# A change to a kernel

A Trainium2 kernel in raw Bass. Each change is traced through the code before it is run; then its result is given, and at the end why.

## The inputs

From the reference program:

~~~python
D_MODEL = 1024
BATCH = 1
SEQ = 256
DEPTH = 2
CHUNK = 64
D_MIX = D_MODEL
D_SSM = D_MIX // 2
SSM_GROUP_DIM = 16
SSM_GROUPS = D_SSM // SSM_GROUP_DIM
SSM_STATE = 64
D_ATTN = D_MIX - D_SSM
HEAD_DIM = 64
N_HEADS = D_ATTN // HEAD_DIM
N_KV_HEADS = 2
GQA_GROUP = N_HEADS // N_KV_HEADS
WINDOW = 128
WINDOW_CHUNKS = WINDOW // CHUNK
D_IN = D_SSM + D_ATTN + 2 * N_KV_HEADS * HEAD_DIM
D_FF = 2816
N_EXPERTS = 8
TOP_K = 2
D_FF_EXPERT = 3584
MOE_BLOCK = 128
N_DENSE = (DEPTH + 1) // 2
N_MOE = DEPTH // 2
RMS_EPS = 1e-6
NEG_INF = -1e30
kernel_name = "hybrid_s5_swa_sink_moe_adaln_trunk"
~~~

The reference program's inputs, by name, type and shape:

~~~text
x: float32 [1, 256, 1024]
c: float32 [1, 1024]
norm_mix_g: float32 [2, 1024]
norm_ffn_g: float32 [2, 1024]
w_ada: float32 [2, 1024, 6144]
b_ada: float32 [2, 6144]
w_in: float32 [2, 1024, 1280]
ssm_lam_re: float32 [2, 32, 64]
ssm_lam_im: float32 [2, 32, 64]
ssm_b_re: float32 [2, 32, 64, 16]
ssm_b_im: float32 [2, 32, 64, 16]
ssm_c_re: float32 [2, 32, 16, 64]
ssm_c_im: float32 [2, 32, 16, 64]
ssm_d: float32 [2, 512]
ssm_log_step: float32 [2, 32]
ssm_w_glu: float32 [2, 512, 512]
attn_sinks: float32 [2, 8]
out_norm_ssm_g: float32 [2, 512]
out_norm_attn_g: float32 [2, 512]
w_out: float32 [2, 1024, 1024]
ffn_w_gate: float32 [1, 1024, 2816]
ffn_w_up: float32 [1, 1024, 2816]
ffn_w_down: float32 [1, 2816, 1024]
moe_w_router: float32 [1, 1024, 8]
moe_w_gate: float32 [1, 8, 1024, 3584]
moe_w_up: float32 [1, 8, 1024, 3584]
moe_w_down: float32 [1, 8, 3584, 1024]
final_norm_g: float32 [1024]
~~~

## The kernel

This version passes the check below. Parts that the changes do not touch are left out, as marked.

~~~python
import math
from contextlib import ExitStack
import concourse.bass as bass
from concourse import mybir
F32 = mybir.dt.float32
F32R = mybir.dt.float32r
I32 = mybir.dt.int32
ALU = mybir.AluOpType
ACT = mybir.ActivationFunctionType
AX = mybir.AxisListType.X
P = 128
D = 1024
KC = D // P
T = 256
TT = T // P
DEPTH = 2
# ... lines 17 to 21 left out
HPK = HEADS // KVH
# ... lines 23 to 25 left out
FT = D_FF // P
E, F_E = 8, 3584
FE_T = F_E // P
FG = F_E // 512
CAP = P
JOBS = E * (T // CAP)
# ... lines 32 to 37 left out
SLOTS = 7
UNIT = 1024
SPLITS = 4
# ... lines 41 to 48 left out
N_PRM = _at
# ... lines 50 to 54 left out
N_CST = _at
SH_M, SC_M, G_M, SH_F, SC_F, G_F = range(6)
def build(nc, x, small, prm, bc, cst, w_ada, b_ada, w_in, w_glu, w_out, w_gate, w_up, w_down,
          moe_gate, moe_up, moe_down, final_g, out):
    with ExitStack() as ctx:
        sem = lambda name: ctx.enter_context(nc.semaphore(name))
        at = [(nc.sbuf_base + 63) // 64 * 64]
        def place(name, shape, dt=F32, offset=None):
            size = 4
            for n in shape[1:]:
                size *= n
            if offset is None:
                offset = at[0]
                at[0] += (size + 63) // 64 * 64
            return nc.alloc_sbuf_tensor_at(name, shape, dt, offset=offset)
# ... lines 70 to 73 left out
        ring = place("ring", [P, SLOTS, 2048])
# ... lines 75 to 77 left out
        xs = place("xs", [P, TT, D])
        xn = place("xn", [P, TT, D])
        r_hT = region(8192)
        hT = place("hT", [P, KC, T], offset=r_hT)
        gate_m = place("gate_m", [P, D])
        gate_f = place("gate_f", [P, D])
        k_st = place("k_st", [P, N_CST])
        prms = place("prms", [P, DEPTH, N_PRM])
# ... lines 86 to 89 left out
        gate_f1 = place("gate_f1", [P, D], offset=r_wide)
# ... lines 91 to 129 left out
        hT_hi = place("hT_hi", [P, KC, T], F32R, offset=r_blk + FT * T * 4)
        hT_lo = place("hT_lo", [P, KC, T], F32R, offset=r_hT)
        sil = place("sil", [P, 2 * T], offset=r_blk + FT * T * 4 + 8192)
        w_hi = [place(f"w_hi{i}", [P, UNIT], F32R, offset=r_split + 8192 * i) for i in range(SPLITS)]
        w_lo = [place(f"w_lo{i}", [P, UNIT], F32R, offset=r_split + 8192 * i + 4096) for i in range(SPLITS)]
# ... lines 135 to 141 left out
        e_sil = place("e_sil", [P, 512], offset=r_tab + 59392)
        sel = place("sel", [P, TT, CAP], offset=r_tab + 61440)
        selT = place("selT", [P, TT, P], offset=r_tab + 62464)
        r_acc = region(8192)
# ... lines 146 to 152 stand in the diff
        idx = place("idx", [P, TT, 8], mybir.dt.uint32)
        idx_f = place("idx_f", [P, TT, 8])
        g1 = place("g1", [P, TT])
        g2 = place("g2", [P, TT])
        oh1 = place("oh1", [P, TT, E])
        oh2 = place("oh2", [P, TT, E])
        chosen = place("chosen", [P, TT, JOBS + 1])
        rank = place("rank", [P, TT, JOBS + 1])
        gate_of = place("gate_of", [P, TT, JOBS + 1])
# ... lines 162 to 164 left out
        ps = ctx.enter_context(nc.psum_tensor("ps", [P, 8, 512], F32))
# ... lines 166 to 170 left out
        def const(name):
            a, b = CST[name]
            return k_st[:, a:b]
# ... lines 174 to 181 left out
        loaded = [sem(f"slot{i}_loaded") for i in range(SLOTS)]
        c_in, small_in, x_in, bc_in, gbias_in, fg_in, stored = (
            sem(n) for n in ("c_in", "small_in", "x_in", "bc_in", "gbias_in", "fg_in", "stored"))
        c_silu, c_spread = sem("c_silu"), sem("c_spread")
        mod_psum, mod_taken, mod_summed, mod_mix, mod_ffn = (
            sem(n) for n in ("mod_psum", "mod_taken", "mod_summed", "mod_mix", "mod_ffn"))
        x_updated, squares, variance, deviation, normed = (
            sem(n) for n in ("x_updated", "squares", "variance", "deviation", "normed"))
        turned, hT_dve, hT_act = sem("turned"), sem("hT_dve"), sem("hT_act")
        projected, proj_out = sem("projected"), sem("proj_out")
        sv_step, sv_angle, sv_trig, sv_ready = (sem(n) for n in ("sv_step", "sv_angle", "sv_trig", "sv_ready"))
        table0, table0_sin, table0_cos, table1 = (sem(n) for n in ("table0", "table0_sin", "table0_cos", "table1"))
        matrices, bu_psum, bu_used, scanned, rotated = (
            sem(n) for n in ("matrices", "bu_psum", "bu_used", "scanned", "rotated"))
        y_psum, y_skip, y_gelu = sem("y_psum"), sem("y_skip"), sem("y_gelu")
        glu_psum, glu_sig, ssm_sq, attn_sq, ss_psum = (
            sem(n) for n in ("glu_psum", "glu_sig", "ssm_sq", "attn_sq", "ss_psum"))
        kz_zero = sem("kz_zero")
        scores, shifted, exps, probs, probs_T, pT_act, pv_psum = (
            sem(n) for n in ("scores", "shifted", "exps", "probs", "probs_T", "pT_act", "pv_psum"))
        head_var, head_dev, head_ready = sem("head_var"), sem("head_dev"), sem("head_ready")
        out_psum, hT_high, hT_split, gu_silu, gu_out, down_psum = (
            sem(n) for n in ("out_psum", "hT_high", "hT_split", "gu_silu", "gu_out", "down_psum"))
        logits, diff, diff_e, picked, rank_psum, routed = (
            sem(n) for n in ("logits", "diff", "diff_e", "picked", "rank_psum", "routed"))
        e_high, e_low, e_free = sem("e_high"), sem("e_low"), sem("e_free")
        e_silu, e_prod, e_turned, eT_high, eT_ready = (
            sem(n) for n in ("e_silu", "e_prod", "e_turned", "eT_high", "eT_ready"))
        sel_made, sel_turned, selT_ready, gathered, hg_mod, hg_high, hg_ready = (
            sem(n) for n in ("sel_made", "sel_turned", "selT_ready", "gathered", "hg_mod", "hg_high", "hg_ready"))
        zeroed, y_out, scattered, added = sem("zeroed"), sem("y_out"), sem("scattered"), sem("added")
        dve_step, dve_job, act_step, pool_step = (
            sem(n) for n in ("dve_step", "dve_job", "act_step", "pool_step"))
        def chain(eng, s):
            done = [0]
            def link(ins):
                done[0] += 1
                ins.then_inc(s, 1)
                eng.wait_ge(s, done[0])
# ... lines 221 to 224 left out
        ON_DVE = [(0, cg) for cg in range(5, 12)] + [(1, cg) for cg in range(12)]
        MODS = [(0, cg) for cg in range(12)] + [(1, cg) for cg in range(12)]
        def of_dve(l, cg):
            return KC - 2 if l == 0 and cg < 10 else KC
        def stream_mod(l, cg):
            for half in range(2):
                if (l, cg) in ON_DVE and (half == 0 or of_dve(l, cg) == KC):
                    used = (mod_summed, ON_DVE.index((l, cg)) + 1)
                else:
                    used = (mod_psum, MODS.index((l, cg)) + 1)
                stream.append((cols(w_ada[l], 4 * half, 4, 512 * cg, 512), (4, 512), used))
# ... lines 236 to 245 left out
        at_mod, at_in, at_glu, at_out, at_gu, at_down = {}, {}, {}, {}, {}, {}
        for l in range(DEPTH):
# ... lines 248 to 263 left out
            if l == 0:
                for g in range(GG):
                    at_gu[g] = len(stream)
                    for i, w in enumerate((w_gate, w_up)):
                        stream.append((cols(w[0], 0, KC, 256 * g, 256), (KC, 256), (e_low, 4 * g + 2 * i + 2)))
                    if g < GU_MODS:
                        stream_mod(*FFN_MODS[g])
                for n in range(GG):
                    at_down[n] = len(stream)
                    stream.append((cols(w_down[0], 2 * n, 2, 0, D), (2, D), (down_psum, n + 1 + n // (GG - 1))))
                    if n in DOWN_MODS:
                        stream_mod(*FFN_MODS[GU_MODS + DOWN_MODS.index(n)])
        U0 = 4 * GG
        base = len(stream)
        def slot(n, shape):
            return ring[:, n % SLOTS, :].rearrange("p (a b) -> p a b", a=shape[0])
        def chunk(eng, n):
            eng.wait_ge(loaded[n % SLOTS], 16 * (n // SLOTS + 1))
            return slot(n, stream[n][1])
        assert PER_JOB % SLOTS == 0 and UPJ % SPLITS == 0 and U0 % SPLITS == 0 and len(FFN_MODS) == GU_MODS + len(DOWN_MODS)
        turns = PER_JOB // SLOTS
        def loaded_by(job, k):
            return 16 * ((base + k) // SLOTS + 1) + 16 * turns * job
        block = ctx.enter_context(nc.Block())
# ... lines 288 to 295 stand in the diff
                    s, v = stream[n - SLOTS][2]
                    sp.wait_ge(s, v)
                sp.dma_start(slot(n, shape), src).then_inc(loaded[n % SLOTS], 16)
            for n in range(base):
                load(n)
                if n == 3:
                    sp.dma_start(xs[:], x[0].rearrange("(t p) d -> p t d", p=P)).then_inc(x_in, 16)
            def load_job(job, expert, first=False):
                def expert_cols(w, k0, kn, c0, cn):
                    return w[bass.ds(expert, 1)].rearrange("a (k p) n -> p (a k) n", p=P)[:, k0:k0 + kn, c0:c0 + cn]
                for k in range(PER_JOB):
                    if k < 4 * FG:
                        w = (moe_gate, moe_up)[k // 2 % 2][0]
                        src, shape = expert_cols(w, 4 * (k % 2), 4, 512 * (k // 4), 512), (4, 512)
                    else:
                        src, shape = expert_cols(moe_down[0], 2 * (k - 4 * FG), 2, 0, D), (2, D)
                    if first and k < SLOTS:
                        sp.wait_ge(*stream[base + k - SLOTS][2])
                    else:
                        sp.wait_ge(e_low, U0 + UPJ * job + 2 * (k - SLOTS + 1))
                    sp.dma_start(slot(base + k, shape), src).then_inc(loaded[(base + k) % SLOTS], 16)
# ... lines 317 to 319 left out
            sp.wait_ge(routed, 1)
# ... lines 321 to 326 left out
            for t in range(TT):
                sp.wait_ge(normed, 2 * 4 + t + 1)
                sp.dma_start(out[0, P * t:P * t + P, :], xn[:, t, :]).then_inc(stored, 16)
            sp.wait_ge(stored, 16 * TT)
# ... lines 331 to 354 left out
        def _(pool):
# ... lines 356 to 360 left out
            def load_gate(dst, src, s):
                pool.dma_start(dst[:], src.partition_broadcast(P)).then_inc(s, 16)
            def make_matrices(l):
                pool.wait_ge(bc_in, 16 * (l + 1))
                pool.wait_ge(small_in, 32)
# ... lines 366 to 391 left out
            def turn_back(l, j):
# ... lines 393 to 408 left out
                nc.gpsimd.tensor_tensor(im, im, st_t[j % 2][:], ALU.add).then_inc(rotated, 1)
# ... lines 410 to 420 left out
            pool.wait_ge(x_updated, 2)
# ... lines 422 to 424 left out
            pool.wait_ge(out_psum, 5)
            pool.wait_ge(mod_psum, 9)
# ... lines 427 to 435 left out
            pool.wait_ge(x_updated, 6)
            load_gate(gate_m, final_g, fg_in)
        @block.scalar
        def _(act):
            link = chain(act, act_step)
            A = nc.scalar.activation
            def norm(n):
                for t in range(TT):
                    act.wait_ge(x_updated, 2 * (n - 1) + t + 1) if n else act.wait_ge(x_in, 16)
                    if n == 2:
                        act.wait_ge(table1, 1)
                    A(xn[:, t, :], xs[:, t, :], ACT.Square, accum_out=sq_sum[:, t:t + 1]).then_inc(squares, 1)
                    act.wait_ge(variance, 2 * n + t + 1)
                    A(rstd[:, t:t + 1], rstd[:, t:t + 1], ACT.Sqrt).then_inc(deviation, 1)
            def modulate(n):
                which = n % 2
                act.wait_ge((mod_mix, mod_ffn)[which], n // 2 + 1)
                act.wait_ge(turned, 4 * (n + 1))
# ... lines 454 to 459 stand in the diff
            a, b = PRM["log_step"]
            A(sv["step"][:], prms[:, :, a:b], ACT.Exp).then_inc(sv_step, 1)
            act.wait_ge(sv_angle, 1)
# ... lines 463 to 466 left out
            for l in range(DEPTH):
# ... lines 468 to 473 left out
                for n, (kind, which) in enumerate(UNITS):
                    act.wait_ge(projected, 12 * l + n + 1)
                    if kind == "u":
                        nc.scalar.copy(uT[:, which, :], ps[:, 7, 0:T]).then_inc(proj_out, 1)
                    elif kind == "q":
                        nc.scalar.mul(qT[:, which, :], ps[:, 7, 0:T], HD ** -0.5).then_inc(proj_out, 1)
                    elif kind == "k":
                        act.wait_ge(kz_zero, l + 1)
                        link(nc.scalar.copy(kz[0:HD, 0, :], ps[0:HD, 7, 0:T]))
                        nc.scalar.copy(kz[HD:P, 1, :], ps[HD:P, 7, 0:T]).then_inc(proj_out, 1)
                    else:
                        nc.scalar.copy(vt[:, which, :], ps[:, 7, 0:P]).then_inc(proj_out, 1)
# ... lines 486 to 499 left out
                for t in range(TT):
                    act.wait_ge(probs_T, 2 * l + t + 1)
                    nc.scalar.copy(pT[:, t, :, :].rearrange("p h n -> p (h n)"),
                                   ps[:, 2 + 2 * t:4 + 2 * t, :].rearrange("p b n -> p (b n)")).then_inc(pT_act, 1)
# ... lines 504 to 528 stand in the diff
            act.wait_ge(diff, 1)
            A(g2[:], g2[:], ACT.Exp).then_inc(diff_e, 1)
            act.wait_ge(routed, 1)
            more = act.value_load(over[0:1, 0:1], min_val=0, max_val=1)
            def gathered_high(job):
                for h in range(2):
                    act.wait_ge(hg_mod, 2 * job + h + 1)
# ... lines 536 to 547 stand in the diff
                    for u in (2 * k, 2 * k + 1):
                        act.wait_ge(e_free, U0 + UPJ * job + u + 1)
# ... lines 550 to 555 stand in the diff
                        nc.scalar.copy(selT[:].rearrange("p t n -> p (t n)"), ps[:, 4, 0:T]).then_inc(selT_ready, 1)
                    g = (k - 5) // 4
                    if (k - 5) % 4 == 0 and 0 <= g < FG:
                        act.wait_ge(e_free, U0 + UPJ * job + SPLITS + 2 * (4 * g + 4))
                        act.wait_ge(e_prod, FG * job + g)
                        A(e_sil[:], ps[:, g % 2, :], ACT.Silu).then_inc(e_silu, 1)
                    g = (k - 10) // 4
                    if (k - 10) % 4 == 0 and 0 <= g < FG:
                        act.wait_ge(e_turned, FG * job + g + 1)
                        nc.scalar.copy(eT_hi[:, 4 * g:4 * g + 4, :].rearrange("p f n -> p (f n)"),
# ... lines 566 to 572 stand in the diff
                    act_job(job)
                products_out(JOBS)
            with act.Else():
                products_out(E)
            norm(4)
        @block.vector
        def _(dve):
            link = chain(dve, dve_step)
            V = nc.vector
            TTo, TS, STT = V.tensor_tensor, V.tensor_scalar, V.scalar_tensor_tensor
            def norm_tile(n, t):
                one = slice(t, t + 1)
                dve.wait_ge(squares, 2 * n + t + 1)
                TS(rstd[:, one], sq_sum[:, one], 1.0 / D, EPS, ALU.mult, ALU.add).then_inc(variance, 1)
                dve.wait_ge(deviation, 2 * n + t + 1)
                link(V.reciprocal(rstd[:, one], rstd[:, one]))
                if n < 4:
                    TS(xn[:, t, :], xs[:, t, :], rstd[:, one], None, ALU.mult).then_inc(normed, 1)
                else:
                    dve.wait_ge(fg_in, 16)
                    STT(xn[:, t, :], xs[:, t, :], rstd[:, one], gate_m[:], ALU.mult, ALU.mult).then_inc(normed, 1)
# ... lines 594 to 596 left out
            def take(l, cg):
                m = MODS.index((l, cg))
                dve.wait_ge(mod_psum, m + 1)
                bank = ps[:, mod_bank(m), :]
                if cg // 2 in (G_M, G_F):
                    dve.wait_ge(gbias_in, 32 if l == 0 else 64)
                    dst = (gate_m if cg // 2 == G_M else (gate_f, gate_f1)[l])[:, 512 * (cg % 2):512 * (cg % 2) + 512]
                    ins = TTo(dst, dst, bank, ALU.add)
                else:
                    if m:
                        dve.wait_ge(mod_taken, m)
                    if (l, cg) in ON_DVE:
                        ins = V.tensor_copy(mod_raw[:, 4 * cg:4 * cg + 4], bank[:, 0:4])
                    for i in () if (l, cg) in ON_DVE else range(4):
                        ins = V.tensor_tensor_reduce(mod_diag[:, i, :], bank[:, P * i:P * i + P], ident, 1.0, 0.0,
                                                     ALU.mult, ALU.add, mod_raw[:, 4 * cg + i:4 * cg + i + 1])
# ... lines 613 to 624 stand in the diff
                    else:
                        STT(part, w, c_act[:, k:k + 1], part, ALU.mult, ALU.add).then_inc(mod_summed, 1)
            def finish_mod(l, which):
                dve.wait_ge(mod_taken, 12 * l + (4 if which == 0 else 10))
# ... lines 629 to 631 left out
                link(TTo(mod_s[:, which, :], raw[:, shift, :], b[:, shift, :], ALU.add))
                link(STT(mod_a[:, which, :], raw[:, scale, :], 1.0, b[:, scale, :], ALU.add, ALU.add))
# ... lines 634 to 636 left out
            def modulate(n):
                which = n % 2
                dve.wait_ge(turned, 4 * n + 2)
                for kc in range(4):
                    TS(hT[:, kc, :], ps[:, 2 + kc // 2, 256 * (kc % 2):256 * (kc % 2) + 256],
                       mod_a[:, which, kc:kc + 1], mod_s[:, which, kc:kc + 1], ALU.mult, ALU.add).then_inc(hT_dve, 1)
            def state_scalars():
                a, b = PRM["lam_re"]
                lre = prms[:, :, a:b]
# ... lines 646 to 681 left out
            V.tensor_copy(c_wide[:], c_act[:].unsqueeze(2).to_broadcast([P, KC, P])).then_inc(c_spread, 1)
            dve.wait_ge(small_in, 32)
# ... lines 684 to 687 left out
            for l in range(DEPTH):
                if l == 0:
                    take(0, 0)
                    first_columns(V, 0, link, range(6, 7), tab_t[0]).then_inc(table0, 1)
# ... lines 692 to 695 left out
                if l == 0:
                    dve.wait_ge(table0, 1)
                    double(V, 0, 7, "cos", link, tab_t[0]).then_inc(table0_cos, 1)
# ... lines 699 to 702 left out
                def skip(u):
                    dve.wait_ge(y_psum, 8 * l + 2 * u + 2)
                    d0 = PRM["d_skip"][0] + u
                    STT(yT[:, u, :], uT[:, u, :], prms[:, l, d0:d0 + 1], ps[:, Y_BANK[u % 2], 0:T],
                        ALU.mult, ALU.add).then_inc(y_skip, 1)
                for j in range(8):
# ... lines 709 to 717 left out
                    link(TTo(zr, zr, rot_a[:], ALU.add))
# ... lines 719 to 721 left out
                    link(TTo(zi, zi, rot_b[:], ALU.subtract))
                    for q in range(2):
                        decay = sv["dec"][:, l, 2 * j + q:2 * j + q + 1].to_broadcast([P, T])
                        for v in (zr, zi):
                            ins = V.tensor_tensor_scan(v[:, q, :], decay, v[:, q, :], 0.0, ALU.mult, ALU.add)
                    if l:
                        link(ins)
                        ins = TTo(st_t[j % 2][:], zi, cs, ALU.mult)
                    ins.then_inc(scanned, 1)
# ... lines 731 to 738 stand in the diff
                if l == 0:
                    take(0, 8)
                    take(0, 9)
# ... lines 742 to 744 left out
                V.tensor_reduce(s_max[HD:P, 0, :], banks(HD, P, 2), AX, ALU.max)
                V.tensor_reduce(s_max[0:HD, 0, :], banks(0, HD, 2)[:, :, 0:CH], AX, ALU.max)
                link(V.tensor_reduce(s_max[:, 1, :], banks(0, P, 4), AX, ALU.max))
                sinks = par(l, "sinks").unsqueeze(1).to_broadcast([P, TT, HEADS])
                link(TTo(s_max[:], s_max[:], sinks, ALU.max))
                link(TTo(sinks_e[:], sinks, s_max[:], ALU.subtract))
                skip(3)
                for t in range(TT):
                    dve.wait_ge(rotated, 8 * l + 7 + t)
                    if t == 0:
                        V.memset(sc[0:HD, 0, :, CH:P], NEG)
                    for p0, p1, kn in ((0, HD, CH), (HD, P, P)) if t == 0 else ((0, P, P),):
                        ins = TTo(sc[p0:p1, t, :, 0:kn], banks(p0, p1, 2 + 2 * t)[:, :, 0:kn],
                                  s_max[p0:p1, t, :].unsqueeze(2).to_broadcast([p1 - p0, HEADS, kn]), ALU.subtract)
# ... lines 759 to 777 left out
                for b in range(2):
                    src = ps[:, 6 + b, :].rearrange("p (c j n) -> p j c n", c=2, j=HPK)
# ... lines 780 to 785 left out
                for u in range(UT):
                    g0 = PRM["g_attn"][0] + u
                    ins = TS(yT[:, UT + u, :], yT[:, UT + u, :], prms[:, l, g0:g0 + 1], None, ALU.mult)
                ins.then_inc(attn_sq, 1)
                dve.wait_ge(ss_psum, 2 * (l + 1))
                TS(head_ss[:, 0:2], ps[:, 4, 0:2], 1.0 / D_SSM, EPS, ALU.mult, ALU.add)
                TS(head_ss[:, 2:4], ps[:, 5, 0:2], 1.0 / D_SSM, EPS, ALU.mult, ALU.add).then_inc(head_var, 1)
                dve.wait_ge(head_dev, l + 1)
                V.reciprocal(head_rs[:], head_rs[:]).then_inc(head_ready, 1)
                dve.wait_ge(head_ready, l + 1)
                def join(t, n, bank, rs):
                    part = slice(512 * n, 512 * n + 512)
                    link(STT(resid[:, n, :], ps[:, bank, :], head_rs[:, rs:rs + 1], gate_m[:, part],
                             ALU.mult, ALU.mult))
                    return TTo(xs[:, t, part], xs[:, t, part], resid[:, n, :], ALU.add)
                for n in range(2):
                    for t in range(TT):
                        dve.wait_ge(out_psum, 5 * l + (1, 1, 2, 3)[2 * n + t])
                        link(join(t, n, 2 * n + t, t))
                for t in range(TT):
                    dve.wait_ge(out_psum, 5 * l + 4 + t)
# ... lines 807 to 825 stand in the diff
                                take(*FFN_MODS[g - 2])
                        if g:
                            product(g - 1)
                    product(GG - 1)
                    for i in range(GU_MODS, len(FFN_MODS)):
                        sum_mod(*FFN_MODS[i], range(KC))
                        if i > GU_MODS:
                            take(*FFN_MODS[i - 1])
                    take(*FFN_MODS[-1])
                    finish_mod(1, 0)
                    finish_mod(1, 1)
                    for t in range(TT):
                        dve.wait_ge(down_psum, GG + t)
                        for n in range(2):
                            bank = (6, 7, 0, 1)[2 * t + n]
                            part = slice(512 * n, 512 * n + 512)
                            link(TTo(resid[:, n, :], ps[:, bank, :], gate_f[:, part], ALU.mult))
                            ins = TTo(xs[:, t, part], xs[:, t, part], resid[:, n, :], ALU.add)
                            if n == 0:
                                link(ins)
                        ins.then_inc(x_updated, 1)
# ... lines 847 to 855 left out
            TTo(g2[:], top[:, :, 1], top[:, :, 0], ALU.subtract).then_inc(diff, 1)
# ... lines 857 to 863 left out
            TTo(chosen[:, :, 2 * E:], oh1[:, :, 0:1], oh2[:, :, 0:1], ALU.add).then_inc(picked, 1)
# ... lines 865 to 874 left out
            V.tensor_copy(rank[:, :, 0:E], r)
            TS(rank[:, :, E:2 * E], r, -float(CAP), None, ALU.add)
            V.tensor_copy(rank[:, :, 2 * E:], r[:, :, 0:1])
            link(V.tensor_reduce(over_f[:], ps[:, 7, 16:16 + E], AX, ALU.max))
# ... lines 879 to 885 left out
            def gathered_mod(job):
                for kc in range(KC):
                    if kc % 4 == 0:
                        dve.wait_ge(gathered, 2 * job + kc // 4 + 1)
                    TS(hg[:, kc, :], ps[:, 2 * (kc // 4), P * (kc % 4):P * (kc % 4) + P],
                       mod_a[:, 1, kc:kc + 1], mod_s[:, 1, kc:kc + 1], ALU.mult, ALU.add).then_inc(
                           hg_mod if kc % 4 == 3 else dve_job, 1)
            def gathered_low(job):
                for h in range(2):
                    dve.wait_ge(hg_high, 2 * job + h + 1)
# ... lines 896 to 921 stand in the diff
                    if (k - 5) % 4 == 0 and 0 <= g < FG:
                        dve.wait_ge(e_silu, FG * job + g + 1)
                        TTo(e_act[:, 512 * g:512 * g + 512], e_sil[:], ps[:, 2 + g % 2, :], ALU.mult).then_inc(e_prod, 1)
                    g = (k - 10) // 4
                    if (k - 10) % 4 == 0 and 0 <= g < FG:
                        dve.wait_ge(eT_high, FG * job + g + 1)
                        hi = eT_hi[:, 4 * g:4 * g + 4, :].rearrange("p f n -> p (f n)").bitcast(F32)
                        TTo(eT_lo[:, 4 * g:4 * g + 4, :].rearrange("p f n -> p (f n)"), ps[:, 4 + g % 2, :], hi,
                            ALU.subtract).then_inc(eT_ready, 1)
                    if k == 31:
                        dve.wait_ge(sel_turned, job + 1)
                        choose(job + 1)
                    if k == 37:
# ... lines 935 to 953 stand in the diff
            M = nc.tensor.matmul
            def mod_wide(l, cg):
                m = MODS.index((l, cg))
                if m >= 4:
                    pe.wait_ge(mod_taken, m)
                for half in range(2):
                    w = chunk(pe, at_mod[l, cg] + half)
                    for k in range(4):
                        ins = M(ps[:, mod_bank(m), :], c_wide[:, 4 * half + k, :], w[:, k, :],
                                start=(half == 0 and k == 0), stop=(half == 1 and k == 3))
                ins.then_inc(mod_psum, 1)
            def mod_ones(l, cg):
# ... lines 966 to 972 stand in the diff
                    ins = M(ps[:, mod_bank(m), :], ones, part, start=True, stop=not rest)
                    for k, w in rest:
                        ins = M(ps[:, mod_bank(m), :], c_wide[:, k, :], w, start=False, stop=(k == KC - 1))
                else:
                    for i in range(4):
                        c = slice(P * i, P * i + P)
                        ins = M(ps[:, mod_bank(m), i:i + 1], part[:, c], ones[:, 0:1], start=True, stop=not rest)
# ... lines 980 to 982 left out
                ins.then_inc(mod_psum, 1)
# ... lines 984 to 992 left out
            def wait_channels(n, kc):
                pe.wait_ge(hT_dve if kc < 4 else hT_act, 4 * n + kc % 4 + 1)
# ... lines 995 to 997 left out
            pe.wait_ge(small_in, 32)
            for l in range(DEPTH):
# ... lines 1000 to 1015 left out
                def drive(j):
                    pe.wait_ge(proj_out, 12 * l + UNITS.index(("u", j // 2)) + 1)
# ... lines 1018 to 1025 left out
                def read_out(j):
# ... lines 1027 to 1029 left out
                    for q in range(2):
                        for mat, st in ((c_re, st_re[j % 2]), (c_im, st_im[j % 2])):
                            first = j % 2 == 0 and q == 0 and mat is c_re
# ... lines 1033 to 1035 left out
                def score():
                    pe.wait_ge(proj_out, 12 * l + UNITS.index(("k", 0)) + 1)
# ... lines 1038 to 1110 left out
                project_out(0, 1, 1).then_inc(out_psum, 1)
                project_out(1, 0, 2).then_inc(out_psum, 1)
                pe.wait_ge(attn_sq, 2 * l + 1)
                sum_squares(5)
                project_out(1, 1, 3).then_inc(out_psum, 1)
                pe.wait_ge(attn_sq, 2 * (l + 1))
                for t in range(TT):
                    if t == 0:
# ... lines 1119 to 1133 stand in the diff
                                for f in range(2):
                                    o = ps[:, 2 + 2 * (g % 2) + i // 2, T * f:T * f + T]
                                    part = slice(P * f, P * f + P)
                                    M(o, hi[:, kk, part], hT_hi[:, kc, :], start=(kc == 0 and f == 0), stop=False,
                                      skip_group_check=True)
                                    M(o, hi[:, kk, part], hT_lo[:, kc, :], start=False, stop=False,
                                      skip_group_check=True)
                                    ins = M(o, lo[:, kk, part], hT_hi[:, kc, :], start=False, stop=(kc == KC - 1),
                                            skip_group_check=True)
                            ins.then_inc(e_free, 1)
# ... lines 1144 to 1147 left out
                    for n in range(FT // 2):
                        w = chunk(pe, at_down[n])
# ... lines 1150 to 1157 left out
                        if n - 2 in DOWN_MODS:
                            mod_ones(*FFN_MODS[GU_MODS + DOWN_MODS.index(n - 2)])
            for t in range(TT):
                for i, kc in enumerate(AS_READY):
                    if t == 0:
                        wait_channels(3, kc)
                    ins = M(ps[:, 6, E * t:E * t + E], hT[:, kc, P * t:P * t + P], w_router[:, kc, :],
# ... lines 1165 to 1167 left out
            M(ps[:, 7, 0:E], const("before"), chosen[:, 0, 0:E], start=True, stop=True)
            M(ps[:, 7, E:2 * E], const("before"), chosen[:, 1, 0:E], start=True, stop=False)
            M(ps[:, 7, E:2 * E], ones, chosen[:, 0, 0:E], start=False, stop=True)
            M(ps[:, 7, 2 * E:3 * E], ones, chosen[:, 0, 0:E], start=True, stop=False)
            M(ps[:, 7, 2 * E:3 * E], ones, chosen[:, 1, 0:E], start=False, stop=True).then_inc(rank_psum, 1)
            pe.wait_ge(routed, 1)
            more = pe.value_load(over[0:1, 0:1], min_val=0, max_val=1)
            def gather(job):
                pe.wait_ge(sel_made, TT * (job + 1))
                for kc in range(KC):
                    for t in range(TT):
                        ins = M(ps[:, 2 * (kc // 4), P * (kc % 4):P * (kc % 4) + P], xn[:, t, P * kc:P * kc + P],
                                sel[:, t, :], start=(t == 0), stop=(t == TT - 1))
                    if kc % 4 == 3:
                        ins.then_inc(gathered, 1)
            def scatter(job):
                pe.wait_ge(y_out, 2 * (job + 1))
                for t in range(TT):
# ... lines 1186 to 1192 stand in the diff
                    if k < 2:
                        pe.wait_ge(hg_ready, 2 * job + k + 1)
                    if k < 4 * FG:
                        g, which, half = k // 4, k // 2 % 2, k % 2
                        bank = ps[:, 2 * which + g % 2, :]
                        if half == 0 and which == 0 and g == 1:
                            pe.wait_ge(added, 4 * (job + 1))
                        if half == 0 and which == 0 and g >= 2:
                            pe.wait_ge(e_prod, FG * job + g - 1)
                        for i in range(2):
                            u = 2 * k + i
                            hi, lo = w_hi[u % SPLITS], w_lo[u % SPLITS]
                            pe.wait_ge(e_low, U0 + UPJ * job + u + 1)
                            for kc in range(2):
                                kk = 4 * half + 2 * i + kc
                                part = slice(512 * kc, 512 * kc + 512)
                                M(bank, hg_hi[:, kk, :], hi[:, part], start=(kk == 0), stop=False)
                                M(bank, hg_lo[:, kk, :], hi[:, part], start=False, stop=False)
                                ins = M(bank, hg_hi[:, kk, :], lo[:, part], start=False, stop=(kk == KC - 1))
                            ins.then_inc(e_free, 1)
                    else:
                        for i in range(2):
                            u = 2 * k + i
                            hi, lo = w_hi[u % SPLITS], w_lo[u % SPLITS]
                            pe.wait_ge(e_low, U0 + UPJ * job + u + 1)
# ... lines 1218 to 1220 left out
                            for h in range(2):
                                part = slice(512 * h, 512 * h + 512)
# ... lines 1223 to 1226 left out
                            ins.then_inc(e_free, 1)
                    if k == 1:
                        scatter(job)
                    if k == 3:
                        pe.wait_ge(sel_made, TT * (job + 1))
                        pe.wait_ge(added, 4 * job + 1)
# ... lines 1233 to 1248 left out
                        gather(job + 1)
            with pe.Fori(0, E) as job:
                pe_one(job)
            with pe.If(more > 0):
                with pe.Fori(E, JOBS) as job:
                    pe_one(job)
                scatter(JOBS)
            with pe.Else():
                scatter(E)
def kernel(x, c, norm_mix_g, norm_ffn_g, w_ada, b_ada, w_in, ssm_lam_re, ssm_lam_im,
           ssm_b_re, ssm_b_im, ssm_c_re, ssm_c_im, ssm_d, ssm_log_step, ssm_w_glu,
           attn_sinks, out_norm_ssm_g, out_norm_attn_g, w_out, ffn_w_gate, ffn_w_up,
           ffn_w_down, moe_w_router, moe_w_gate, moe_w_up, moe_w_down, final_norm_g):
    import numpy as np
    import concourse.bacc as bacc
# ... lines 1264 to 1273 left out
    prm = np.concatenate([
# ... lines 1275 to 1287 left out
    cst = np.concatenate([
# ... lines 1289 to 1304 left out
~~~

## The check

Each version is built for the chip and then run in the instruction-level simulator with its race detector on. The run must end, and the outputs must be finite and agree with the reference within bounds. A version can fail by a data race, a semaphore race, a deadlock, NaN or inf, wrong values, a read of memory that it has not written, or a refusal by the build. The simulator fills memory that was never written with NaN and refuses most reads of bytes that still belong to an earlier tile.

## Change 1, to the kernel above

~~~diff
--- before.py
+++ after.py
@@ -146,7 +146,7 @@
         st_re = [place(f"st_re{i}", [P, 2, T], offset=(r_split + 24576, r_split + 30720)[i]) for i in range(2)]
         st_im = [place(f"st_im{i}", [P, 2, T], offset=(r_split + 26624, r_acc + 6144)[i]) for i in range(2)]
         acc = place("acc", [P, TT, D], offset=r_acc)
-        mod_acc = place("mod_acc", [P, 2, 512], offset=r_acc)
+        mod_acc = place("mod_acc", [P, 3, 512], offset=r_acc)
         mod_diag = place("mod_diag", [P, 4, P], offset=r_acc + 4096)
         lg = place("lg", [P, TT, E])
         top = place("top", [P, TT, 8])
@@ -288,8 +288,6 @@
         @block.sync
         def _(sp):
             sp.dma_start(smalls[:], small).then_inc(c_in, 16)
-            sp.dma_start(prms[:], prm).then_inc(small_in, 16)
-            sp.dma_start(k_st[:], cst).then_inc(small_in, 16)
             def load(n):
                 src, shape, _ = stream[n]
                 if n >= SLOTS:
@@ -454,6 +452,8 @@
                 for kc in range(4, KC):
                     A(hT[:, kc, :], ps[:, 2 + kc // 2, 256 * (kc % 2):256 * (kc % 2) + 256], ACT.Identity,
                       bias=mod_s[:, which, kc:kc + 1], scale=mod_a[:, which, kc:kc + 1]).then_inc(hT_act, 1)
+            act.dma_start(prms[:], prm).then_inc(small_in, 16)
+            act.dma_start(k_st[:], cst).then_inc(small_in, 16)
             act.wait_ge(c_in, 16)
             A(c_act[:], c_col, ACT.Silu).then_inc(c_silu, 1)
             act.wait_ge(small_in, 32)
@@ -504,25 +504,28 @@
                 act.wait_ge(head_var, l + 1)
                 A(head_rs[:], head_ss[:], ACT.Sqrt).then_inc(head_dev, 1)
                 norm(2 * l + 1)
+                if l == 0:
+                    def high(g, i):
+                        src = chunk(act, at_gu[g] + i // 2)
+                        act.wait_ge(e_free, 4 * g + i + 1)
+                        nc.scalar.copy(w_hi[i][:], src[:, 4 * (i % 2):4 * (i % 2) + 4, :]).then_inc(e_high, 1)
+                    high(0, 0)
+                    high(0, 1)
                 modulate(2 * l + 1)
                 if l == 0:
-                    act.wait_ge(hT_dve, 8)
-                    act.wait_ge(hT_act, 8)
-                    link(nc.scalar.copy(hT_hi[:, 4:, :], hT[:, 4:, :]))
-                    nc.scalar.copy(hT_hi[:, 0:4, :], hT[:, 0:4, :]).then_inc(hT_high, 1)
+                    for half, done in ((0, hT_dve), (1, hT_act)):
+                        act.wait_ge(done, 8)
+                        nc.scalar.copy(hT_hi[:, 4 * half:4 * half + 4, :],
+                                       hT[:, 4 * half:4 * half + 4, :]).then_inc(hT_high, 1)
                     def silu(g):
                         act.wait_ge(e_free, SPLITS + 4 * (g + 1))
                         if g:
                             act.wait_ge(gu_out, g)
                         A(sil[:], ps[:, 2 + 2 * (g % 2), :], ACT.Silu).then_inc(gu_silu, 1)
-                    act.wait_ge(e_free, SPLITS)
                     for g in range(GG):
                         for i in range(4):
-                            u = 4 * g + i
-                            src = chunk(act, at_gu[g] + i // 2)
-                            if u >= SPLITS:
-                                act.wait_ge(e_free, u + 1)
-                            nc.scalar.copy(w_hi[i][:], src[:, 4 * (i % 2):4 * (i % 2) + 4, :]).then_inc(e_high, 1)
+                            if g or i >= 2:
+                                high(g, i)
                         if g:
                             silu(g - 1)
                     silu(GG - 1)
@@ -536,12 +539,10 @@
                     nc.scalar.copy(hg_hi[:, 4 * h:4 * h + 4, :], hg[:, 4 * h:4 * h + 4, :]).then_inc(hg_high, 1)
             def products_out(job):
                 act.wait_ge(e_free, U0 + UPJ * job + SPLITS)
-                act.wait_ge(scattered, job)
+                act.wait_ge(scattered, 2 * job)
                 for h in range(2):
                     nc.scalar.copy(y_sb[:, 512 * h:512 * h + 512], ps[:, 6 + h, :]).then_inc(y_out, 1)
-            gathered_high(0)
-            act.wait_ge(zeroed, 1)
-            def act_job(job):
+            def act_job(job, first=False):
                 for k in range(PER_JOB):
                     n = base + k
                     act.wait_ge(loaded[n % SLOTS], loaded_by(job, k))
@@ -550,6 +551,9 @@
                         nc.scalar.copy(w_hi[u % SPLITS][:],
                                        ring[:, n % SLOTS, UNIT * (u % 2):UNIT * (u % 2) + UNIT]).then_inc(e_high, 1)
                     if k == 1:
+                        if first:
+                            gathered_high(0)
+                            act.wait_ge(zeroed, 1)
                         products_out(job)
                     if k == 6:
                         act.wait_ge(sel_turned, job + 1)
@@ -566,7 +570,8 @@
                                        ps[:, 4 + g % 2, :]).then_inc(eT_high, 1)
                     if k == 38:
                         gathered_high(job + 1)
-            with act.Fori(0, E) as job:
+            act_job(0, first=True)
+            with act.Fori(1, E) as job:
                 act_job(job)
             with act.If(more > 0):
                 with act.Fori(E, JOBS) as job:
@@ -613,12 +618,12 @@
                 ins.then_inc(mod_taken, 1)
             def sum_mod(l, cg, ks):
                 d = ON_DVE.index((l, cg))
-                part = mod_acc[:, d % 2, :]
+                part = mod_acc[:, d % 3, :]
                 for k in ks:
                     w = chunk(dve, at_mod[l, cg] + k // 4)[:, k % 4, :]
                     if k == 0:
-                        if d >= 2:
-                            dve.wait_ge(mod_psum, MODS.index(ON_DVE[d - 2]) + 1)
+                        if d >= 3:
+                            dve.wait_ge(mod_psum, MODS.index(ON_DVE[d - 3]) + 1)
                         link(TS(part, w, c_act[:, 0:1], None, ALU.mult))
                     elif k < of_dve(l, cg) - 1:
                         link(STT(part, w, c_act[:, k:k + 1], part, ALU.mult, ALU.add))
@@ -731,8 +736,8 @@
                     if j in (3, 5, 7):
                         skip((j - 3) // 2)
                     if l == 0:
-                        if j in (2, 4, 5, 7):
-                            take(0, {2: 4, 4: 5, 5: 6, 7: 7}[j])
+                        if j in (3, 5, 6, 7):
+                            take(0, {3: 4, 5: 5, 6: 6, 7: 7}[j])
                         if j in (0, 2, 4, 5, 6):
                             cg = (5, 0, 6, 0, 7, 8, 9)[j]
                             sum_mod(0, cg, range(of_dve(0, cg)))
@@ -807,19 +812,28 @@
                     link(join(t, 0, 4 + 2 * t, 2 + t))
                     join(t, 1, 5 + 2 * t, 2 + t).then_inc(x_updated, 1)
                     norm_tile(2 * l + 1, t)
+                if l == 0:
+                    def low(g, i):
+                        dve.wait_ge(e_high, 4 * g + i + 1)
+                        part = ring[:, (at_gu[g] + i // 2) % SLOTS, UNIT * (i % 2):UNIT * (i % 2) + UNIT]
+                        TTo(w_lo[i][:], part, w_hi[i][:].bitcast(F32), ALU.subtract).then_inc(e_low, 1)
+                    low(0, 0)
                 modulate(2 * l + 1)
                 if l == 0:
-                    dve.wait_ge(hT_high, 1)
-                    TTo(hT_lo[:], hT[:], hT_hi[:].bitcast(F32), ALU.subtract).then_inc(hT_split, 1)
+                    low(0, 1)
+                    for half in range(2):
+                        dve.wait_ge(hT_high, half + 1)
+                        part = slice(4 * half, 4 * half + 4)
+                        TTo(hT_lo[:, part, :], hT[:, part, :], hT_hi[:, part, :].bitcast(F32),
+                            ALU.subtract).then_inc(hT_split, 1)
                     def product(g):
                         dve.wait_ge(gu_silu, g + 1)
                         TTo(a_T[:, 2 * g:2 * g + 2, :].rearrange("p f n -> p (f n)"), sil[:],
                             ps[:, 3 + 2 * (g % 2), :], ALU.mult).then_inc(gu_out, 1)
                     for g in range(GG):
                         for i in range(4):
-                            dve.wait_ge(e_high, 4 * g + i + 1)
-                            part = ring[:, (at_gu[g] + i // 2) % SLOTS, UNIT * (i % 2):UNIT * (i % 2) + UNIT]
-                            TTo(w_lo[i][:], part, w_hi[i][:].bitcast(F32), ALU.subtract).then_inc(e_low, 1)
+                            if g or i >= 2:
+                                low(g, i)
                             if 1 <= g <= GU_MODS:
                                 sum_mod(*FFN_MODS[g - 1], (2 * i, 2 * i + 1))
                             if i == 2 and 2 <= g <= GU_MODS + 1:
@@ -896,26 +910,41 @@
                     TTo(hg_lo[:, 4 * h:4 * h + 4, :], hg[:, 4 * h:4 * h + 4, :],
                         hg_hi[:, 4 * h:4 * h + 4, :].bitcast(F32), ALU.subtract).then_inc(hg_ready, 1)
             def add_products(job):
-                dve.wait_ge(scattered, job + 1)
                 dve.wait_ge(added, 4 * job)
                 for t in range(TT):
+                    dve.wait_ge(scattered, 2 * job + t + 1)
                     for h in range(2):
                         part = slice(512 * h, 512 * h + 512)
                         STT(acc[:, t, part], ps[:, (4, 5, 1, 3)[2 * t + h], :], gate_of[:, t, bass.ds(job, 1)],
                             acc[:, t, part], ALU.mult, ALU.add).then_inc(added, 1)
+            def last_products(job):
+                dve.wait_ge(added, 4 * job)
+                for t in range(TT):
+                    link(TTo(acc[:, t, :], acc[:, t, :], gate_f1[:], ALU.mult))
+                    link(TTo(xs[:, t, :], xs[:, t, :], acc[:, t, :], ALU.add))
+                for t in range(TT):
+                    dve.wait_ge(scattered, 2 * job + t + 1)
+                    for h in range(2):
+                        part = slice(512 * h, 512 * h + 512)
+                        link(STT(acc[:, t, part], ps[:, (4, 5, 1, 3)[2 * t + h], :], gate_of[:, t, job:job + 1],
+                                 gate_f1[:, part], ALU.mult, ALU.mult))
+                        ins = TTo(xs[:, t, part], xs[:, t, part], acc[:, t, part], ALU.add)
+                    ins.then_inc(x_updated, 1)
             choose(0)
-            link(V.memset(selT[:], 0.0))
-            link(V.memset(ps[:, 6:8, :], 0.0))
-            V.memset(acc[:], 0.0).then_inc(zeroed, 1)
-            gathered_mod(0)
-            gathered_low(0)
-            def dve_one(job):
+            def dve_one(job, first=False):
                 for k in range(PER_JOB):
                     n = base + k
                     for u in (2 * k, 2 * k + 1):
                         dve.wait_ge(e_high, U0 + UPJ * job + u + 1)
                         TTo(w_lo[u % SPLITS][:], ring[:, n % SLOTS, UNIT * (u % 2):UNIT * (u % 2) + UNIT],
                             w_hi[u % SPLITS][:].bitcast(F32), ALU.subtract).then_inc(e_low, 1)
+                    if k == 0 and first:
+                        gathered_mod(0)
+                        gathered_low(0)
+                        link(V.memset(selT[:], 0.0))
+                        link(V.memset(ps[:, 6:8, :], 0.0))
+                        V.memset(acc[:], 0.0).then_inc(zeroed, 1)
+                        dve.wait_ge(zeroed, 1)
                     if k == 3:
                         add_products(job)
                     g = (k - 5) // 4
@@ -935,19 +964,15 @@
                         gathered_mod(job + 1)
                     if k == 39:
                         gathered_low(job + 1)
-            with dve.Fori(0, E) as job:
+            dve_one(0, first=True)
+            with dve.Fori(1, E) as job:
                 dve_one(job)
             with dve.If(more > 0):
                 with dve.Fori(E, JOBS) as job:
                     dve_one(job)
-                add_products(JOBS)
-                dve.wait_ge(added, 4 * (JOBS + 1))
+                last_products(JOBS)
             with dve.Else():
-                add_products(E)
-                dve.wait_ge(added, 4 * (E + 1))
-            for t in range(TT):
-                link(TTo(acc[:, t, :], acc[:, t, :], gate_f1[:], ALU.mult))
-                TTo(xs[:, t, :], xs[:, t, :], acc[:, t, :], ALU.add).then_inc(x_updated, 1)
+                last_products(E)
             norm(4)
         @block.tensor
         def _(pe):
@@ -966,7 +991,7 @@
                 m, d = MODS.index((l, cg)), ON_DVE.index((l, cg))
                 pe.wait_ge(mod_taken, m if m <= 10 else m - 1)
                 pe.wait_ge(mod_summed, d + 1)
-                part = mod_acc[:, d % 2, :]
+                part = mod_acc[:, d % 3, :]
                 k0 = of_dve(l, cg)
                 rest = [(k, chunk(pe, at_mod[l, cg] + 1)[:, k - 4, :]) for k in range(k0, KC)]
                 if cg // 2 in (G_M, G_F):
@@ -1119,15 +1144,19 @@
                         pe.wait_ge(head_var, l + 1)
                     project_out(2, t, 4 + 2 * t)
                     project_out(3, t, 5 + 2 * t).then_inc(out_psum, 1)
+                if l == 0:
+                    pe.wait_ge(out_psum, 5)
+                    pe.sem_inc(e_free, 2)
                 turn(2 * l + 1)
                 if l == 0:
-                    pe.wait_ge(hT_split, 1)
-                    pe.sem_inc(e_free, SPLITS)
+                    pe.sem_inc(e_free, SPLITS - 2)
                     for g in range(GG):
                         if g >= 2:
                             pe.wait_ge(gu_out, g - 1)
                         for i in range(4):
                             pe.wait_ge(e_low, 4 * g + i + 1)
+                            if g == 0 and i < 2:
+                                pe.wait_ge(hT_split, i + 1)
                             hi, lo = (v[i][:].rearrange("p (k n) -> p k n", k=4) for v in (w_hi, w_lo))
                             for kk in range(4):
                                 kc = 4 * (i % 2) + kk
@@ -1186,7 +1215,7 @@
                     for h in range(2):
                         ins = M(ps[:, (4, 5, 1, 3)[2 * t + h], :], selT[:, t, :], y_sb[:, 512 * h:512 * h + 512],
                                 start=True, stop=True)
-                ins.then_inc(scattered, 1)
+                    ins.then_inc(scattered, 1)
             gather(0)
             def pe_one(job):
                 for k in range(PER_JOB):
~~~

### Trace

**1. The diff in order.**
- mod_acc grows from 4096 to 6144 bytes at r_acc.
- The prms and k_st DMAs move from the SP queue to the ACT queue.
- ACT: high(0,0) and high(0,1) precede modulate(1). hT_hi is made in halves, with hT_high now 2.
- ACT: products_out waits scattered 2*job. gathered_high(0) and the zeroed wait move to k==1 of a peeled job 0.
- sum_mod rotates three parts and its wait looks back three. Four takes move to j = 3, 5, 6, 7.
- DVE: low(0,0) before modulate, low(0,1) after. hT_lo is made in halves.
- DVE: add_products waits per t, last_products is new, and the zeroing moves to k==0 of peeled job 0.
- PE: mod_acc uses d%3, e_free is raised by 2 and 2, hT_split waits are per half, and scattered rises once per t.

**2. Does mod_acc part 2 hit mod_diag?** Part 2 covers r_acc+4096..6143, exactly mod_diag's bytes. st_im1 begins at 6144, so it is clear. mod_diag is written only by take for cg 0..4 of layer 0, the last being take(0,4), now at j=3. Part 2 is first written for d=2, (0,7), at j=4. Both writers are DVE, a strict FIFO, and linked instructions at j=4 (`link(TTo(zr, zr, rot_a[:], ALU.add))`) wait for a later DVE completion. PE never reads mod_diag. After (0,4) every take copies from the bank. The overlap is separated in time.

**3. Part reuse.** d=3, (0,8), at j=5 waits mod_psum for ON_DVE[0]=(0,5), value 6. take(0,5), just before, waits the same 6. d=4 at j=6 waits for (0,6), value 7, and take(0,6) precedes it. PE reads `mod_acc[:, d % 3, :]` after mod_summed d+1. In the middle, d=8 waits for ON_DVE[5], which used part 2. Consistent.

**4. Can the later takes starve PE?** mod_ones(0,5) waits mod_taken 5, which now arrives at j=3 instead of 2. (0,6) waits 6, from j=5 instead of 4; (0,7) waits 7, from j=6 instead of 5. A cycle would need PE to place one of these ahead of work that DVE waits for first, such as a drive whose scan comes before that take or a `read_out` that `skip` waits for. The PE calls in that loop are in left-out lines and cannot be checked. This stays open as a residual risk.

**5. Small loads.** Two ACT-queue DMAs raise small_in to 32. Every printed reader waits for 32, the full count of both. c_in is separate. Closed.

**6. Early high and low.** PE waits out_psum 5, the layer-0 total, then adds 2. high(0,0) needs 1 and high(0,1) needs 2. Could a PE read of r_split (st_re0 at +24576) still run? out_psum 5 is attached to the last projection, and TensorE matmuls complete in order, so no. DVE's joins come before x_updated 2, on which ACT's norm waits. Other r_split occupants are in left-out lines. Both highs read chunk at_gu[0]; only that one load is needed.
Is there a cycle? DVE low(0,0) waits e_high 1, then ACT, then PE's increment, which stands before turn. normed for both tiles is raised before low(0,0), so turn proceeds. DVE modulate follows. No cycle in the printed lines.

**7. Remaining e_free credits.** After turn, 2 more give 4. high(0,2) needs 3 and follows the hT_hi copies on ACT. The old hT_split wait before these credits is gone. Its other duty was guarding hT_lo and banks 2 and 3 for PE. That is now `pe.wait_ge(hT_split, i + 1)` for g=0, i<2.
i=0 uses kc 0..3, half 0; i=1 uses kc 4..7, half 1. i=2,3 follow both. Bank 2, written at i=0, was read by DVE modulate, completed before hT_split 1. ACT's reads of banks 4 and 5 end before hT_high 2, hence before g=1.

**8. hT_lo in place.** hT_lo shares r_hT with hT. Half 0 is overwritten after hT_high 1, when ACT has copied half 0. Half 1 goes after hT_high 2, and ACT waited hT_act 8 before it. Slices match byte for byte. e_high and e_low totals remain 4 per g: i=0,1 of g=0 are skipped in the loop exactly once on each engine.

**9. Peeled job 0.** e_free stands at U0+4 after the dense part. ACT k=0 makes u=0,1, DVE k=0 makes their lows, then gathered_mod(0) waits gathered 1 and 2, from gather(0), which needs choose(0), still earlier. ACT k=1 makes u=2,3 with e_free U0+3 and U0+4, then gathered_high(0) gets hg_mod. DVE gathered_low(0) gets hg_high, then zeroes and raises zeroed. ACT then runs products_out(0). PE k=0 waits hg_ready 1; scatter(0) waits y_out 2, after zeroed. No cycle.
May PE begin before the memset of banks 6 and 7? It writes bank 0 for k=0,1, already read by gathered_mod. Banks 6 and 7 belong to the down products from k=28. selT is zero before y_out 2 lets scatter(0) read it; ACT rewrites it only at k=6. acc is zeroed and waited before k=3. Waits with value 0 in the peeled code are satisfied at once.
ACT and DVE peel job 0 and run 1..E-1; PE still runs 0..E-1. Eight jobs each.

**10. scattered.** PE gives 2 per job. products_out(j) waits 2j, covering y_sb reads of scatter(j-1). add_products waits 2j+1 then 2j+2. DVE reads banks 4,5 while PE writes 1,3: different banks, so no collision. PE's later use of bank 4 waits added 4j+1; banks 5, 1 and 3 wait added 4(j+1) at g=1.

**11. last_products.** With job E, added 4E is the total from jobs 0..7, and 4*JOBS on the other path. acc times gate_f1 goes into xs, each linked. Then bank * gate_of * gate_f1 goes into acc, with one PSUM input and one pointer scalar, legal on VectorE. The link precedes the xs add. The old acc bytes were read by a linked add. This distributes the former (acc + p*g)*gate_f1. gate_of has 17 columns, so index 16 fits.
x_updated gains one per t, reaching 7 and 8, which norm(4) awaits. The h=0 add completes before the linked STT of h=1. PE's reads of xn end before scatter(E), so ACT's Square may overwrite xn.

**12. Weighing.** No printed line gives a fault. The riskiest new access is mod_acc part 2 over mod_diag, closed by take(0,4) at j=3 preceding `sum_mod(0, cg, ...)` for (0,7) at j=4 on DVE. What remains is the unseen PE order against the delayed takes, and unseen r_split occupants. The forecast is a pass.

Verdict before the run: it passes the check (chance of passing: 77 in 100).

### Result

The version deadlocked.

~~~text
DeadlockException: Deadlock detected!
simulate(): machine quiescent with 15 timeline(s) still parked — deadlock:
  Core 0: DVE waits for an instruction of its own.
  The program has branches, so an instruction said to be still to come may never run.
  Core 0: DVE is stuck at I-5494 (TensorTensor, kernel.py:924): dve_step (Sem194) is 317 and must be >= 325. DVE I-5494 (TensorTensor, kernel.py:924) would add 1, but DVE is stuck at it; 8 more instructions would add to it.
  Core
~~~

## Trying a fix

The message stops DVE at line 924, counted through the diff the `xs` add in the first loop of `last_products`, with `dve_step` 317 against 325. `chain` counts `done[0]` while the code is written out, but change 1 puts `link` inside `last_products`, called in both `If` and `Else`. One call has 4 links in its first loop and 4 in its second, 8 in all. In `Else` the first link raises 316 to 317 but demands 316 + 8 + 1 = 325; the unrun `If` never supplies those 8. Had `If` run, `norm(4)` would demand 8 too many instead. A repair can make both branches count from one value and leave `dve_step` untouched: a separate semaphore with a fresh chain per call does both and keeps every ordering wait. No other printed link stands in a branch.

~~~diff
--- before.py
+++ after.py
@@ -211,6 +211,6 @@
             sem(n) for n in ("sel_made", "sel_turned", "selT_ready", "gathered", "hg_mod", "hg_high", "hg_ready"))
         zeroed, y_out, scattered, added = sem("zeroed"), sem("y_out"), sem("scattered"), sem("added")
-        dve_step, dve_job, act_step, pool_step = (
-            sem(n) for n in ("dve_step", "dve_job", "act_step", "pool_step"))
+        dve_step, dve_job, act_step, pool_step, last_step = (
+            sem(n) for n in ("dve_step", "dve_job", "act_step", "pool_step", "last_step"))
         def chain(eng, s):
             done = [0]
@@ -919,4 +919,5 @@
                             acc[:, t, part], ALU.mult, ALU.add).then_inc(added, 1)
             def last_products(job):
+                link = chain(dve, last_step)
                 dve.wait_ge(added, 4 * job)
                 for t in range(TT):
~~~

Only one branch runs, so `last_step` goes from 0 to 8 there and each link asks exactly what has been issued. `dve_step` stays at 316 until `norm(4)` asks 317 and 318 on either path. The cost is one more semaphore; `dve_step` is Sem194, well under 256. A race elsewhere in the change that the deadlock hid remains possible, but the waits in `last_products` order its reads and writes, so a pass is likely. Chance of passing: 88 in 100.

The patched version passed the check.

The run confirms the count on the arm that it took; the earlier message places that in `Else`, so the `If` arm rests on the code, and the patched version was not run on a chip. The patch cures the fault: every wait in `last_products` stays, now with a threshold that its own arm can reach. It gives up one semaphore and no part of the change. The printed lines show no second place to mend.

## Why change 1 failed

A build-time count is a valid threshold only if at least that many increments are executed on the path that waits. The rule comes from the code. Before the change the arms called `add_products`, whose waits are computed from the job number, and the linked multiplies stood after the branch. The Trainium skill's page on debugging hangs lists unsatisfiable semaphore waits as a cause, so a chip would hang too.

The trace in hindsight. Step 11 went wrong. It accepted "each linked" in `last_products` as protection, and checked `added` on both paths and `x_updated`, but not the counter behind `link`. It assumed that a link's threshold matches the increments executed, although `done[0] += 1` is printed in `chain` and both calls are printed in the diff.

Step 12's "No printed line gives a fault" falls with step 11. Step 1 says that four takes move, but `take(0, 7)` stays at j = 7, so three move. Step 2 names the wrong last writer of `mod_diag`, and step 12 repeats it: `cg // 2 in (G_M, G_F)` sends (0, 4) to the gate branch, so only `take` for cg 0 to 3 writes `mod_diag`. For the same reason not every later `take` copies from the bank, as step 2 says: those of the gate columns add it to `dst`. The conclusion stands, because `take(0, 4)` waits for `mod_psum` 5, and PE's `mod_wide` for that column waits for `mod_taken` 4 first.

Two of the three peeled memsets of step 9 are linked too, but are emitted and executed once, so their count holds.

To carry over. When a change moves instructions into a runtime If, Else or loop, check each wait whose threshold comes from a build-time counter: count the increments emitted against those executed on each path, through the code after it.
